# A change to a kernel

A Trainium2 kernel in raw Bass. Each change is traced through the code before it is run; then its result is given, and at the end why.

## The inputs

From the reference program:

~~~python
D_MODEL = 1024
BATCH = 1
SEQ = 256
DEPTH = 2
CHUNK = 64
N_MIXERS = 2
N_HEADS = 16
HEAD_DIM = D_MODEL // N_HEADS
IDX_HEADS = 8
IDX_DIM = 64
TOPK_MAX = 256
Q_BLOCK = 128
ATTN_SPLITS = (D_MODEL, 2 * D_MODEL, 3 * D_MODEL,
               3 * D_MODEL + IDX_HEADS * IDX_DIM,
               3 * D_MODEL + IDX_HEADS * IDX_DIM + IDX_DIM)
ATTN_PROJ = 3 * D_MODEL + IDX_HEADS * IDX_DIM + IDX_DIM + IDX_HEADS
SSM_WIDTH = D_MODEL
SSM_GROUP = 16
SSM_GROUPS = SSM_WIDTH // SSM_GROUP
SSM_STATE = 64
SSM_GROUP_BLOCK = 16
D_FF = 2816
CONV_WIDTH = 3
EPS = 1e-6
kernel_name = 'hybrid_dsa_s5_convffn_adaln'
_drawn_inputs = setup_inputs
def setup_inputs(seed: int = 0) -> dict:
    key = jax.random.key(seed)
    ks = jax.random.split(key, 24)
    f32 = jnp.float32
    n_attn = (DEPTH + 1) // 2
    n_ssm = DEPTH // 2
    G, P, GS = SSM_GROUPS, SSM_STATE, SSM_GROUP
    def nrm(k, shape, std):
        return std * jax.random.normal(k, shape, f32)
    lam_im_base = math.pi * jnp.arange(P, dtype=f32)
    return {
        'x': nrm(ks[0], (BATCH, SEQ, D_MODEL), 1.0),
        'c': nrm(ks[1], (BATCH, D_MODEL), 1.0),
        'mod_w': nrm(ks[2], (DEPTH, D_MODEL, 6 * D_MODEL), 0.5 * D_MODEL ** -0.5),
        'mod_b': nrm(ks[3], (DEPTH, 6 * D_MODEL), 0.02),
        'norm_mix_g': 1.0 + nrm(ks[4], (DEPTH, D_MODEL), 0.02),
        'norm_ffn_g': 1.0 + nrm(ks[5], (DEPTH, D_MODEL), 0.02),
        'attn_w_in': nrm(ks[6], (n_attn, D_MODEL, ATTN_PROJ), D_MODEL ** -0.5),
        'attn_w_out': nrm(ks[7], (n_attn, D_MODEL, D_MODEL), D_MODEL ** -0.5),
        'ssm_w_in': nrm(ks[8], (n_ssm, D_MODEL, SSM_WIDTH), D_MODEL ** -0.5),
        'ssm_lam_re': -0.5 + nrm(ks[9], (n_ssm, G, P), 0.01),
        'ssm_lam_im': lam_im_base + nrm(ks[10], (n_ssm, G, P), 0.01),
        'ssm_log_dt': jax.random.uniform(ks[11], (n_ssm, G), f32,
                                         minval=math.log(1e-3), maxval=math.log(1e-1)),
        'ssm_b_re': nrm(ks[12], (n_ssm, G, P, GS), (2.0 * GS) ** -0.5),
        'ssm_b_im': nrm(ks[13], (n_ssm, G, P, GS), (2.0 * GS) ** -0.5),
        'ssm_c_re': nrm(ks[14], (n_ssm, G, GS, P), 0.5),
        'ssm_c_im': nrm(ks[15], (n_ssm, G, GS, P), 0.5),
        'ssm_d': nrm(ks[16], (n_ssm, G, GS), 1.0),
        'ssm_w_glu': nrm(ks[17], (n_ssm, SSM_WIDTH, 2 * D_MODEL), SSM_WIDTH ** -0.5),
        'ffn_w_up': nrm(ks[18], (DEPTH, D_MODEL, 2 * D_FF), D_MODEL ** -0.5),
        'ffn_conv_w': nrm(ks[19], (DEPTH, CONV_WIDTH, 2 * D_FF), CONV_WIDTH ** -0.5),
        'ffn_conv_b': nrm(ks[20], (DEPTH, 2 * D_FF), 0.02),
        'ffn_w_down': nrm(ks[21], (DEPTH, D_FF, D_MODEL), D_FF ** -0.5),
        'final_g': 1.0 + nrm(ks[22], (D_MODEL,), 0.02),
    }
def setup_inputs(seed=0):
    import zlib
    import numpy as np
    out = dict(_drawn_inputs(seed))
    spreads = {}
    factors = {'norm_mix_g': 2.717,
     'norm_ffn_g': 6.643,
     'ssm_lam_re': 200.0,
     'ffn_conv_b': 7.192,
     'final_g': 24.568,
     'ssm_lam_im': 64.0,
     'ssm_log_dt': 64.0,
     'ssm_b_re': 64.0,
     'ssm_b_im': 64.0,
     'ssm_c_re': 64.0,
     'ssm_c_im': 64.0}
    for name, (base, spread) in spreads.items():
        noise = np.random.default_rng([zlib.crc32(name.encode()), seed]).standard_normal(out[name].shape)
        drawn = base * np.exp(spread * noise) if base else spread * noise
        out[name] = __import__('jax').numpy.asarray(drawn.astype(out[name].dtype))
    for name, factor in factors.items():
        out[name] = (out[name] * factor).astype(out[name].dtype)
    return out
~~~

## The kernel

This version passes the check below. Parts that the changes do not touch are left out, as marked.

~~~python
from contextlib import ExitStack
import numpy as np
import concourse.bass as bass
from concourse import mybir
from concourse.bass import ds
F32 = mybir.dt.float32
F32R = mybir.dt.float32r
ALU = mybir.AluOpType
ACT = mybir.ActivationFunctionType
AX = mybir.AxisListType
P = 128
D = 1024
KT = D // P
T = 256
HEADS, HD = 16, 64
PAIRS = HEADS // 2
IH = 8
KEEP = T // 4
FF = 2816
FT = FF // P
EPS = 1e-6
RAW, SPL = 6, 3
N_IN = 30
N_OUT = KT
N_FFN = 3 * FT
N_SIN = KT
N_GLU = 2 * KT
W_IN = 0
W_OUT = W_IN + N_IN
W_FFN0 = W_OUT + N_OUT
W_SIN = W_FFN0 + N_FFN
W_GLU = W_SIN + N_SIN
W_FFN1 = W_GLU + N_GLU
N_SLOTS = W_FFN1 + N_FFN
S_KI, S_WI, S_QI, S_Q, S_K, S_V = 0, 1, 2, 6, 14, 22
CH = 6 * D // 512
MS = 4
LCH = 4
NJ = T // LCH
PR = 32
TWO_PI = 6.283185307179586
ROUND = 12582912.0
C1, C2 = 6.28125, 0.0019350051879882812
C3 = TWO_PI - C1 - C2
NEG = -3.0e38
TAKEN = -3.3e38
MASKED = -1.0e30
PRM = ["lr", "li", "ldt", "dt", "th", "mag", "sin", "cos", "are", "aim", "cre", "cim", "rho", "frac",
       "t0", "t1", "t2", "t3"]
PRM_IN = 3
def build(nc, t):
    with ExitStack() as ctx:
        def sb(name, shape, dt=F32):
            return ctx.enter_context(nc.sbuf_tensor(name, shape, dt))
        def sem(name):
            return ctx.enter_context(nc.semaphore(name))
# ... lines 57 to 69 left out
        ident = sb("ident", [P, P])
        ones = sb("ones", [P, P])
        craw = sb("craw", [P, KT])
        cond = sb("cond", [P, KT])
        prm = sb("prm", [P, len(PRM), PR])
        conv = sb("conv", [P, 2, 4, 2 * FT])
        modc = sb("modc", [P, 2 * 48])
        modb = sb("modb", [P, 2 * 48])
        gains = sb("gains", [P, 5, KT])
# ... lines 79 to 82 left out
        jrow = sb("jrow", [P, NJ])
        slope = sb("slope", [P, HEADS])
        epsc = sb("epsc", [P, 1])
        zrow = sb("zrow", [1, 512], mybir.dt.bfloat16)
        tmp = tmp8[:].rearrange("p (k t) -> p k t", k=KT)
        def carve(cursor, n):
            a = arena[:, cursor[0]:cursor[0] + n]
            cursor[0] += n
            return a
# ... lines 92 to 107 left out
        ATT_END = cur[0]
# ... lines 109 to 137 left out
        def pr(name):
            return prm[:, PRM.index(name), :]
        acc = ctx.enter_context(nc.psum_tensor("acc", [P, 4, 512], F32))
        up = ctx.enter_context(nc.psum_tensor("up", [P, 2, 512], F32))
        gv = ctx.enter_context(nc.psum_tensor("gv", [P, 512], F32))
        misc = ctx.enter_context(nc.psum_tensor("misc", [P, 512], F32))
# ... lines 144 to 146 left out
        prm_in = sem("prm_in")
        early_in = sem("early_in")
# ... lines 149 to 151 left out
        x_in = sem("x_in")
# ... lines 153 to 157 left out
        cols_done = sem("cols_done")
        mod_col = sem("mod_col")
# ... lines 160 to 190 left out
        N_PRM, N_EARLY, N_SMALL = 2, 5, 4
        N_SSM = 4
        block = ctx.enter_context(nc.Block())
        @block.sync
        def _(sp_):
            def load_w(n, i=0, free=True):
                if free:
                    sp_.wait_ge(lo_ready, n + RAW * i - RAW + 1)
                sp_.dma_start(raw[:, n % RAW, :], t["w"][n + RAW * i, :, :]).then_inc(w_loaded[n % RAW], 16)
            def load_m(c, i=0):
                for s in range(MS):
                    if not (isinstance(c, int) and isinstance(i, int) and c + i == 0):
                        sp_.wait_ge(mod_used, (c + i - 1) * MS + s + 1)
                    sp_.dma_start(mraw[:, s, :], t["mw"][(c + i) * MS + s, :, :]).then_inc(m_loaded[s], 16)
            sp_.dma_start(craw[:], t["cond"]).then_inc(cond_in, 16)
            load_m(0)
            for s in range(3 * MS):
                sp_.dma_start(early[:, s, :], t["mw"][MS + s, :, :]).then_inc(m_early[s], 16)
            for n in range(RAW):
                load_w(n, free=False)
            for dst, name in ((conv[:], "conv"), (dcol[:], "dcol"), (slope[:], "slope"), (ndist, "ndist")):
                sp_.dma_start(dst, t[name]).then_inc(small_in, 16)
            load_m(4)
            with sp_.Fori(0, 4) as i:
                for n in range(RAW, 2 * RAW):
                    load_w(n, i)
            for n in range(W_OUT, W_OUT + RAW):
                load_w(n)
            with sp_.Fori(0, 7) as i:
                load_m(5, i)
            load_w(W_OUT + 6)
            load_w(W_OUT + 7)
            for n in range(W_FFN0, W_FFN0 + RAW):
                load_w(n)
            load_m(CH)
            with sp_.Fori(0, 9) as i:
                for n in range(W_FFN0 + RAW, W_FFN0 + 2 * RAW):
                    load_w(n, i)
                load_m(CH + 1, i)
            for n in range(W_FFN0 + 10 * RAW, W_FFN0 + 11 * RAW):
                load_w(n)
            load_m(2 * CH - 2)
            for n in range(W_SIN, W_SIN + 3):
                load_w(n)
            load_m(2 * CH - 1)
            first = W_SIN + 3
            loops = (N_SLOTS - first) // RAW
            with sp_.Fori(0, loops) as i:
                for n in range(first, first + RAW):
                    load_w(n, i)
            for n in range(first + RAW * loops, N_SLOTS):
                load_w(n)
            for m in range(KT):
                sp_.wait_ge(fin_ready, m + 1)
                sp_.dma_start(t["out"][:, m, :], tmp[:, m, :]).then_inc(out_done, 16)
            sp_.wait_ge(out_done, 16 * KT)
        @block.tensor
        def _(pe):
            def three(out, n, cols, xh, xl, first, last, skip=False):
                w_h, w_l = whi[:, n % SPL, cols:cols + P], wlo[:, n % SPL, cols:cols + P]
                pe.matmul(out, w_h, xh, start=first, stop=False, skip_group_check=skip)
                pe.matmul(out, w_h, xl, start=False, stop=False, skip_group_check=skip)
                return pe.matmul(out, w_l, xh, start=False, stop=last, skip_group_check=skip)
            def project(out, n, i=0, phase=None):
                pe.wait_ge(lo_ready, n + RAW * i + 1)
                for k in range(KT):
                    if phase is not None:
                        pe.wait_ge(act_lo, KT * phase + k + 1)
                    mm = three(out, n, k * P, hh[:, k, :], hl[:, k, :], k == 0, k == KT - 1)
                mm.then_inc(slot_used, 1)
            def gemv(c, i=0):
                if not (isinstance(i, int) and c + i == 0):
                    pe.wait_ge(gm_ready, c + i)
                for s in range(MS):
                    src = mraw[:, s, :]
                    if c == 0:
                        pe.wait_ge(m_loaded[s], 16)
                    elif c < 4:
                        src = early[:, (c - 1) * MS + s, :]
                        pe.wait_ge(m_early[(c - 1) * MS + s], 16)
                    else:
                        pe.wait_ge(m_loaded[s], 16 * (c + i - 2))
                    for kk in range(2):
                        k = 2 * s + kk
                        j = k % 4
                        mm = pe.matmul(gv[32 * j:32 * j + 1, :], cond[:, k:k + 1], src[:, kk * 512:kk * 512 + 512],
                                       start=(k < 4), stop=(k >= 4))
                    mm.then_inc(mod_used, 1)
            def columns(c, i=0):
                pe.wait_ge(gm_ready, c + i + 1)
                if not (isinstance(i, int) and c + i == 0):
                    pe.wait_ge(mod_col, c + i)
                for q in range(4):
                    mm = pe.matmul(misc[:, q:q + 1], gm[:, q * P:(q + 1) * P], ones[:, 0:1], start=True, stop=True)
                mm.then_inc(cols_done, 1)
            def open_bank(bank):
                pe.matmul(bank, zrow[:, 0:P], zrow[:], start=True, stop=True, skip_group_check=True)
            def project_two(outs, n, phase, opened=False):
                pe.wait_ge(lo_ready, n + 2)
                for k in range(KT):
                    pe.wait_ge(act_lo, KT * phase + k + 1)
                    for j in range(2):
                        mm = three(outs[j], n + j, k * P, hh[:, k, :], hl[:, k, :], k == 0 and not opened,
                                   k == KT - 1, skip=True)
                        if k == KT - 1:
                            mm.then_inc(slot_used, 1)
            def norm(n, chunks, spread):
                pe.wait_ge(gm_ready, chunks)
                for k in range(KT):
                    pe.wait_ge(sq_ready, KT * n + k + 1)
                    mm = pe.matmul(gv[32 * (k % 4):32 * (k % 4) + 1, 0:T], ones[:, 0:1], tmp[:, k, :],
                                   start=(k < 4), stop=(k >= 4))
                mm.then_inc(ssum, 1)
                pe.wait_ge(sum_row, n + 1)
                pe.wait_ge(mod_col, chunks)
                for h in range(2):
                    mm = pe.matmul(misc[:, 4 + h:5 + h], gm[:, h * P:(h + 1) * P], ones[:, 0:1], start=True, stop=True)
                mm.then_inc(csum, 1)
                for h in range(2):
                    pe.wait_ge(diag_ready, 2 * n + h + 1)
                    mm = pe.matmul(spread[:, h * P:(h + 1) * P], ones[:], diag[:, h, :], start=True, stop=True)
                mm.then_inc(rstd_ready, 1)
            pe.wait_ge(set_up, 2)
            pe.wait_ge(cond_ready, 1)
            gemv(0)
            gemv(1)
            pe.wait_ge(early_in, 16 * N_EARLY)
            columns(0)
            columns(1)
            norm(0, 2, up[:, 0, 0:T])
            gemv(2)
            gemv(3)
            columns(2)
            columns(3)
            for n in range(RAW):
                if n >= 2:
                    pe.wait_ge(qkv_ready, n - 1)
                if n == 0:
                    project_two((up[:, 0, 0:T], up[:, 1, 0:T]), 0, 0)
                elif n > 1:
                    project(up[:, n % 2, 0:T], n)
            pe.wait_ge(qkv_ready, RAW)
            for qt in range(2):
                mm = pe.transpose(misc[:, qt * P:(qt + 1) * P], qkv[:, S_WI, qt * P:(qt + 1) * P], ident[:])
            mm.then_inc(idx_done, 1)
            for step, (qt, keys) in enumerate(((1, T), (0, P))):
                if step:
                    pe.wait_ge(idx_relu, 1)
# ... lines 339 to 351 left out
            with pe.Fori(0, PAIRS // 2) as i:
                def scores(a):
                    pe.wait_ge(stage_ready, 3 * (2 * i + a + 1))
                    pe.wait_ge(act_lo, KT + 2 * i + a - 1)
                    for e in range(2):
                        r = HD * e
                        pe.matmul(acc[:, 2 * a + e, 0:T], stage[r:r + HD, a, 0, P:T], stage[r:r + HD, a, 1, :],
                                  start=True, stop=True)
                        pe.matmul(acc[:, 2 * a + e, T:T + P], stage[r:r + HD, a, 0, 0:P], stage[r:r + HD, a, 1, 0:P],
                                  start=True, stop=True)
                    for kt in range(2):
                        mm = pe.transpose(acc[:, 2 * a + kt, 384:512], stage[:, a, 2, kt * P:(kt + 1) * P], ident[:])
                    mm.then_inc(s_done, 1)
                def turn(a):
                    pe.wait_ge(p_ready, 4 * (2 * i + a + 1))
                    if a:
                        pe.wait_ge(tr_out, 2 * i + 1)
                    for e in range(2):
                        for b, src in ((0, T), (1, 0), (2, P)):
                            mm = pe.transpose(up[:, e, b * P:(b + 1) * P], sp[:, a, e, src:src + P], ident[:])
                    mm.then_inc(tr_done, 1)
                def values(a):
                    pe.wait_ge(tr_out, 2 * i + a + 1)
                    for e in range(2):
                        o = acc[HD * e:HD * e + HD, 2 * a, :]
                        pe.matmul(o[:, 0:T], vsb[:, a, 0, HD * e:HD * e + HD], pt[:, a, e, 0:T], start=True, stop=False)
                        mm = pe.matmul(o[:, P:T], vsb[:, a, 1, HD * e:HD * e + HD], pt[:, a, e, T:T + P],
                                       start=False, stop=True)
                    mm.then_inc(pv_done, 1)
                scores(0)
                scores(1)
                gemv(4, 2 * i)
                turn(0)
                columns(4, 2 * i)
                gemv(5, 2 * i)
                turn(1)
                values(0)
                columns(5, 2 * i)
                values(1)
            for m in range(KT):
                if m >= 4:
                    pe.wait_ge(x_upd, m - 3)
                project(acc[:, (m + 1) % 4, 0:T], W_OUT + m, phase=1 if m == 0 else None)
            norm(1, CH, misc[:, T:2 * T])
            def ffn_phase(layer, base, phase):
                def up_step(par, n_v, i=0):
                    project(up[:, par, 0:T], n_v, i)
                    project(up[:, par, T:2 * T], n_v + 1, i)
                def down_step(par, n, i, s, last=False):
                    pe.wait_ge(lo_ready, n + RAW * i + 1)
                    pe.wait_ge(a_lo, FT * layer + s + 1)
                    for m in range(KT):
                        mm = three(acc[:, m // 2, (m % 2) * T:(m % 2 + 1) * T], n, m * P, ah[:, par, :], al[:, par, :],
                                   False, last, skip=True)
                        if last and m % 2 and m < KT - 1:
                            mm.then_inc(fold_done, 1)
                    mm.then_inc(slot_used, 1)
                open_bank(up[:, 0, :])
                project_two((up[:, 0, 0:T], up[:, 0, T:2 * T]), base, phase, opened=True)
                up_step(1, base + 2)
                for b in range(4):
                    open_bank(acc[:, b, :])
                with pe.Fori(0, 10) as i:
                    if layer == 0:
                        gemv(CH, i)
                    for h in range(2):
                        n = base + 4 + 3 * h
                        down_step(h, n, i, 2 * i + h)
                        pe.wait_ge(conv_s, 4 * (FT * layer + 2 * i + h + 1))
                        up_step(h, n + 1, i)
                        if layer == 0 and h == 0:
                            columns(CH, i)
                if layer == 0:
                    gemv(2 * CH - 2)
                down_step(0, base + 64, 0, 20)
                if layer == 0:
                    columns(2 * CH - 2)
                    gemv(2 * CH - 1)
                down_step(1, base + 65, 0, 21, last=True)
                if layer == 0:
                    columns(2 * CH - 1)
            ffn_phase(0, W_FFN0, 2)
            norm(2, 2 * CH, misc[:, T:2 * T])
            pe.wait_ge(pw, PW_K)
            for mt in range(KT):
                for q in range(4):
                    pair = mt * 4 + q
                    for r in range(2):
                        mm = pe.matmul(up[32 * q:32 * q + 32, mt // 4, (mt % 4) * P:(mt % 4 + 1) * P],
                                       bpow[:, r, pair, LCH - 1, :], cpow[:, :, r, pair * 32:pair * 32 + 32],
                                       start=(r == 0), stop=(r == 1))
            mm.then_inc(k_done, 1)
            pe.wait_ge(mod_col, 2 * CH)
            def transpose_b(mt):
                if mt:
                    pe.wait_ge(bt_act, mt)
                    pe.wait_ge(bt_dve, mt)
                for r, bank in ((0, gv), (1, misc)):
                    for q in range(4):
                        mm = pe.transpose(bank[:, q * P:(q + 1) * P], bpow_r[:, r, (4 * mt + q) * P:(4 * mt + q + 1) * P],
                                          ident[:])
                mm.then_inc(bt_done, 1)
            def stack_u(mt):
                pe.wait_ge(u_ready, mt + 1)
                for q in range(4):
                    for l in range(LCH):
                        mm = pe.matmul(acc[32 * l:32 * l + 32, mt % 2, T + q * NJ:T + (q + 1) * NJ],
                                       ident[:, 32 * q:32 * q + 32], u[:, mt, :, l], start=True, stop=True)
                mm.then_inc(st_done, 1)
            def inject(mt):
                pe.wait_ge(bt_act, mt + 1)
                pe.wait_ge(bt_dve, mt + 1)
                pe.wait_ge(st_ready, mt + 1)
                if mt >= 2:
                    pe.wait_ge(v_read, 2 * mt - 2)
                for r in range(2):
                    for q in range(4):
                        c = (4 * mt + q) * P
                        mm = pe.matmul(acc[:, 2 + mt % 2, (2 * q + r) * NJ:(2 * q + r + 1) * NJ],
                                       bpow_r[:, r, c:c + P], ust[:, mt % 2, q, :], start=True, stop=True)
                mm.then_inc(v_done, 1)
            def lags(mt):
                if mt == 0:
                    pe.wait_ge(k_out, 4)
                if mt >= 2:
                    pe.wait_ge(yv_ready, mt - 1)
                y = up[:, mt % 2, 0:T].rearrange("p (j l) -> p j l", l=LCH)
                for lag in range(LCH):
                    pe.matmul(y[:, :, lag:LCH], kbd[:, mt, lag, :], u[:, mt, :, 0:LCH - lag],
                              start=(lag == 0), stop=False, skip_group_check=True)
# ... lines 482 to 518 left out
            pe.wait_ge(set_up, 3)
            norm(3, 2 * CH, misc[:, T:2 * T])
            ffn_phase(1, W_FFN1, 5)
            norm(4, 2 * CH, misc[:, T:2 * T])
        @block.scalar
        def _(act):
            def split_hi(n, i=0, ring=True):
                act.wait_ge(w_loaded[n % RAW], 16 * (n // RAW + 1 + i))
                if ring:
                    act.wait_ge(slot_used, n + RAW * i - SPL + 1)
                act.activation(whi[:, n % SPL, :], raw[:, n % RAW, :], ACT.Copy).then_inc(hi_ready, 1)
            def row_out(c, i=0):
                act.wait_ge(mod_used, MS * (c + i + 1))
                if not (isinstance(i, int) and c + i == 0):
                    act.wait_ge(cols_done, c + i)
                act.activation(gm[:], gv[:], ACT.Copy).then_inc(gm_ready, 1)
            def square(norm, k):
                if norm == 0:
                    if k % 2 == 0:
                        act.wait_ge(x_in, 64)
                else:
                    act.wait_ge(x_upd, KT * (norm - 1) + k + 1)
                act.activation(tmp[:, k, :], x[:, k, :], ACT.Square).then_inc(sq_ready, 1)
            def root(norm):
                act.wait_ge(ssum, norm + 1)
                act.wait_ge(cols_done, 2 if norm == 0 else CH if norm == 1 else 2 * CH)
                act.activation(gm[:, 0:T], gv[:, 0:T], ACT.Copy).then_inc(sum_row, 1)
                act.wait_ge(csum, norm + 1)
                act.activation(rt[:], misc[:, 4:6], ACT.Sqrt, scale=1.0 / D, bias=epsc[:, 0:1]).then_inc(rt_ready, 1)
            def norm_hi(norm, phase, sh):
                for k in range(KT):
                    act.wait_ge(hp_ready, KT * norm + k + 1)
                    act.activation(hh[:, k, :], tmp[:, k, :], ACT.Identity, bias=modc[:, sh + k:sh + k + 1]).then_inc(act_hi, 1)
            act.wait_ge(cond_in, 16)
            act.activation(cond[:], craw[:], ACT.Silu).then_inc(cond_ready, 1)
            act.wait_ge(prm_in, 16 * N_PRM)
            act.activation(pr("dt"), pr("ldt"), ACT.Exp).then_inc(prm_a, 1)
            act.wait_ge(prm_v, 1)
# ... lines 557 to 559 left out
            act.activation(pr("cos"), pr("t3"), ACT.Sin).then_inc(prm_a, 1)
            row_out(0)
            row_out(1)
            for k in range(KT):
                square(0, k)
            act.wait_ge(early_in, 16 * N_EARLY)
            root(0)
            row_out(2)
            act.wait_ge(prm_v, PRM_TAB)
            act.activation(tab, tab, ACT.Sin, scale=TWO_PI * (1 - 2 ** -23)).then_inc(tab_ready, 1)
            row_out(3)
            for n in range(SPL):
                split_hi(n, ring=False)
            act.wait_ge(mod_col, 4)
            norm_hi(0, 0, 8)
            for n in range(RAW):
                act.wait_ge(slot_used, n + 1)
                act.activation(qkv[:, n, :], up[:, n % 2, 0:T], ACT.Copy).then_inc(qkv_ready, 1)
                split_hi(n + SPL)
            for step, keys in enumerate((T, P)):
                act.wait_ge(idx_done, step + 2)
                if step:
                    act.wait_ge(idx_acc, 8)
                act.activation(rbuf[:, :, :, 0:keys], acc[:].rearrange("p b (h t) -> p b h t", h=2)[:, :, :, 0:keys],
                               ACT.Relu, scale=HD ** -0.5).then_inc(idx_relu, 1)
            with act.Fori(1, N_IN // RAW) as i:
# ... lines 586 to 589 left out
            with act.Fori(0, PAIRS // 2) as i:
# ... lines 591 to 597 left out
                def turned(a):
                    act.wait_ge(tr_done, 2 * i + a + 1)
                    act.activation(pt[:, a, :, :], up[:, :, 0:384], ACT.Copy).then_inc(tr_out, 1)
                def out_hi(a):
                    act.wait_ge(pv_done, 2 * i + a + 1)
                    act.activation(hh_f[:, ds((2 * i + a) * T, T)], acc[:, 2 * a, 0:T], ACT.Copy).then_inc(act_hi, 1)
                row_out(4, 2 * i)
                turned(0)
                row_out(5, 2 * i)
                turned(1)
                out_hi(0)
                out_hi(1)
            for m in range(KT):
                square(1, m)
                split_hi(W_OUT + m + SPL)
            root(1)
            norm_hi(1, 2, 24)
            def ffn_phase(layer, base):
                def chain_a(par, s, need):
                    act.wait_ge(slot_used, need)
                    for e in range(2):
                        act.activation(cb[:, par, e, :], up[:, par, e * T:(e + 1) * T], ACT.Identity,
                                       scale=conv[:, layer, 2, ds(s + e * FT, 1)],
                                       bias=conv[:, layer, 3, ds(s + e * FT, 1)]).then_inc(tap, 1)
                def chain_b(par, s, cnt, down_used=None):
                    act.wait_ge(conv_s, 4 * (cnt + 1))
                    act.activation(sg[:, par, :], cb[:, par, 1, :], ACT.Silu).then_inc(sg_ready, 1)
                    act.wait_ge(am, cnt + 1)
                    if down_used is not None:
                        act.wait_ge(slot_used, down_used)
                    act.activation(ah[:, par, :], ab[:, par, :], ACT.Copy).then_inc(a_hi, 1)
                off = FT * layer
                chain_a(0, 0, base + 2)
                split_hi(base + 3)
                chain_b(0, 0, off)
                split_hi(base + 4)
                split_hi(base + 5)
                with act.Fori(0, 10) as i:
                    for h in range(2):
                        par = 1 - h
                        chain_a(par, 2 * i + 1 + h, base + 4 + 3 * h + RAW * i)
                        if layer == 0 and h == 0:
                            row_out(CH, i)
                        split_hi(base + 6 + 3 * h, i)
                        chain_b(par, 2 * i + 1 + h, off + 2 * i + 1 + h, base + 2 + 3 * h + RAW * i)
                        split_hi(base + 7 + 3 * h, i)
                        split_hi(base + 8 + 3 * h, i)
                chain_a(1, FT - 1, base + 64)
                if layer == 0:
                    row_out(2 * CH - 2)
                chain_b(1, FT - 1, off + FT - 1, base + 62)
                if layer == 0:
                    split_hi(base + 66)
                    row_out(2 * CH - 1)
                    split_hi(base + 67)
            act.wait_ge(small_in, 16 * N_SMALL)
            ffn_phase(0, W_FFN0)
            for k in range(KT):
                square(2, k)
            root(2)
# ... lines 658 to 666 left out
            def gelu(mt):
                act.wait_ge(yv_ready, mt + 1)
                act.activation(yg[:, mt, :], yv[:, mt % 2, :], ACT.Gelu_apprx_tanh).then_inc(yg_ready, 1)
            def hi(mt):
                act.wait_ge(yg_ready, mt + 1)
                act.activation(hh[:, mt, :], yg[:, mt, :], ACT.Copy).then_inc(act_hi, 1)
# ... lines 673 to 708 left out
        def _(dve):
            def split_lo(n, i=0):
                dve.wait_ge(hi_ready, n + RAW * i + 1)
                dve.tensor_tensor(wlo[:, n % SPL, :], raw[:, n % RAW, :], whi[:, n % SPL, :].bitcast(F32),
                                  ALU.subtract).then_inc(lo_ready, 1)
            def col_out(c, i=0):
                dve.wait_ge(cols_done, c + i + 1)
                dve.tensor_tensor(modc[:, ds(4 * (c + i), 4)], misc[:, 0:4], modb[:, ds(4 * (c + i), 4)],
                                  ALU.add).then_inc(mod_col, 1)
            def scale_columns(norm, sc):
                dve.wait_ge(mod_col, (sc + 8) // 4)
                dve.scalar_tensor_tensor(amul[:, norm, :], modc[:, sc:sc + KT], 1.0, gains[:, norm, :],
                                         ALU.add, ALU.mult).then_inc(amul_ready, 1)
            def normalise(norm):
                dve.wait_ge(rt_ready, norm + 1)
                dve.reciprocal(rt[:], rt[:]).then_inc(ri_norm, 1)
                dve.wait_ge(ri_norm, norm + 1)
                for h in range(2):
                    dve.tensor_scalar(diag[:, h, :], ident[:], rt[:, h:h + 1], None, ALU.mult).then_inc(diag_ready, 1)
            def scaled(norm, k, spread=misc[:, T:2 * T]):
                dve.scalar_tensor_tensor(tmp[:, k, :], x[:, k, :], amul[:, norm, k:k + 1], spread,
                                         ALU.mult, ALU.mult).then_inc(hp_ready, 1)
            def low_in(k, phase, sh):
                dve.wait_ge(act_hi, KT * phase + k + 1)
                dve.scalar_tensor_tensor(hl[:, k, :], tmp[:, k, :], modc[:, sh + k:sh + k + 1],
                                         hh[:, k, :].bitcast(F32), ALU.add, ALU.subtract).then_inc(act_lo, 1)
            def norm_out(norm, phase, sh):
                dve.wait_ge(amul_ready, norm + 1)
                dve.wait_ge(rstd_ready, norm + 1)
                scaled(norm, 0)
                scaled(norm, 1)
                for k in range(KT):
                    low_in(k, phase, sh)
                    if k + 2 < KT:
                        scaled(norm, k + 2)
# ... lines 744 to 746 left out
            def step(ins):
                ins.then_inc(prm_v, 1)
                np_[0] += 1
                dve.wait_ge(prm_v, np_[0])
# ... lines 751 to 790 left out
            step(dve.tensor_tensor(ang, pr("frac").unsqueeze(2).broadcast_to(shape),
                                   jrow[:].unsqueeze(1).broadcast_to(shape), ALU.mult))
            step(dve.tensor_scalar(tsin, ffn[:], ROUND, -ROUND, ALU.add, ALU.add))
            dve.wait_ge(early_in, 16 * N_EARLY)
            col_out(0)
            step(dve.tensor_tensor(tsin, ffn[:], tsin, ALU.subtract))
            col_out(1)
            scale_columns(0, 0)
            step(dve.tensor_scalar(ffn[:], ffn[:], 0.25, None, ALU.add))
# ... lines 800 to 805 left out
            for k in range(KT):
                scaled(0, k, up[:, 0, 0:T])
            col_out(2)
            col_out(3)
            split_lo(0)
            split_lo(1)
            for k in range(KT):
                low_in(k, 0, 8)
                if k == 3:
                    split_lo(2)
            for n in range(RAW):
                split_lo(n + SPL)
            dve.wait_ge(idx_done, 1)
            dve.tensor_scalar(wit, misc[:, 0:T].rearrange("p (q n) -> p q n", q=2)[:, :, 0:IH], float(IH) ** -0.5, None,
                              ALU.mult).then_inc(wit_ready, 1)
            dve.wait_ge(wit_ready, 1)
            for step, (qt, keys, off) in enumerate(((1, T, 0), (0, P, T))):
                dve.wait_ge(idx_relu, step + 1)
                for h in range(IH):
                    r = rbuf[:, h % 4, h // 4, 0:keys]
                    out = scr[:, off:off + keys]
                    if h == 0:
                        dve.tensor_scalar(out, r, wit[:, qt, h:h + 1], None, ALU.mult).then_inc(idx_acc, 1)
                    else:
                        dve.wait_ge(idx_acc, step * 8 + h)
                        dve.scalar_tensor_tensor(out, r, wit[:, qt, h:h + 1], out, ALU.mult, ALU.add).then_inc(idx_acc, 1)
# ... lines 832 to 850 left out
            with dve.Fori(0, PAIRS // 2) as i:
# ... lines 852 to 867 left out
                    dve.wait_ge(ri_ready, 2 * i + a + 1)
                    for e in range(2):
                        dve.tensor_scalar(sp[:, a, e, 0:T], sp[:, a, e, 0:T], ri[:, a, e:e + 1], None,
                                          ALU.mult).then_inc(p_ready, 1)
                        dve.tensor_scalar(sp[:, a, e, T:T + P], sp[:, a, e, T:T + P], ri[:, a, 2 + e:3 + e], None,
                                          ALU.mult).then_inc(p_ready, 1)
                col_out(4, 2 * i)
                for a in range(2):
                    if a == 1:
                        col_out(5, 2 * i)
                    dve.wait_ge(act_hi, KT + 2 * i + a + 1)
                    dve.tensor_tensor(hl_f[:, ds((2 * i + a) * T, T)], acc[:, 2 * a, 0:T],
                                      hh_f[:, ds((2 * i + a) * T, T)].bitcast(F32), ALU.subtract).then_inc(act_lo, 1)
            scale_columns(1, 32)
            dve.wait_ge(mod_col, CH)
            def residual(psum, k, gate):
                dve.scalar_tensor_tensor(x[:, k, :], psum, modc[:, gate + k:gate + k + 1], x[:, k, :],
                                         ALU.mult, ALU.add).then_inc(x_upd, 1)
# ... lines 886 to 893 left out
            def ffn_phase(layer, base):
                def conv_rest(par, s, cnt):
                    dve.wait_ge(tap, 2 * (cnt + 1))
                    for back in range(2):
                        for e in range(2):
                            if back:
                                dve.wait_ge(conv_s, 4 * cnt + e + 1)
                            w = conv[:, layer, 1 - back, ds(s + e * FT, 1)]
                            dve.scalar_tensor_tensor(cb[:, par, e, 1 + back:T], up[:, par, e * T:e * T + T - 1 - back], w,
                                                     cb[:, par, e, 1 + back:T], ALU.mult, ALU.add).then_inc(conv_s, 1)
                def gate(par, cnt):
                    dve.wait_ge(sg_ready, cnt + 1)
                    dve.tensor_tensor(ab[:, par, :], sg[:, par, :], cb[:, par, 0, :], ALU.mult).then_inc(am, 1)
                def low(par, cnt):
                    dve.wait_ge(a_hi, cnt + 1)
                    dve.tensor_tensor(al[:, par, :], ab[:, par, :], ah[:, par, :].bitcast(F32),
                                      ALU.subtract).then_inc(a_lo, 1)
                off = FT * layer
                conv_rest(0, 0, off)
                split_lo(base + 3)
                gate(0, off)
                low(0, off)
                split_lo(base + 4)
                split_lo(base + 5)
                with dve.Fori(0, 10) as i:
                    for h in range(2):
                        par = 1 - h
                        cnt = off + 2 * i + 1 + h
                        conv_rest(par, 2 * i + 1 + h, cnt)
                        split_lo(base + 6 + 3 * h, i)
                        gate(par, cnt)
                        low(par, cnt)
                        if layer == 0 and h == 1:
                            col_out(CH, i)
                        split_lo(base + 7 + 3 * h, i)
                        split_lo(base + 8 + 3 * h, i)
                conv_rest(1, FT - 1, off + FT - 1)
                gate(1, off + FT - 1)
                low(1, off + FT - 1)
                if layer == 0:
                    col_out(2 * CH - 2)
                    split_lo(base + 66)
                    split_lo(base + 67)
                for k in range(KT):
                    if k < KT - 2:
                        dve.wait_ge(fold_done, 3 * layer + k // 2 + 1)
                    else:
                        dve.wait_ge(slot_used, base + N_FFN)
                    residual(acc[:, k // 2, (k % 2) * T:(k % 2 + 1) * T], k, 48 * layer + 40)
            ffn_phase(0, W_FFN0)
            col_out(2 * CH - 1)
            scale_columns(2, 48)
            scale_columns(3, 48 + 32)
            normalise(2)
            split_lo(W_SIN + 2)
            norm_out(2, 3, 56)
            dve.wait_ge(k_done, 1)
# ... lines 951 to 977 left out
            def skip(mt):
                dve.wait_ge(y_done, mt + 1)
                if mt >= 2:
                    dve.wait_ge(yg_ready, mt - 1)
                dve.scalar_tensor_tensor(yv[:, mt % 2, :], ffn[:, mt * T:(mt + 1) * T], dcol[:, mt:mt + 1],
                                         up[:, mt % 2, 0:T], ALU.mult, ALU.add).then_inc(yv_ready, 1)
            def low(mt):
                dve.wait_ge(act_hi, 4 * KT + mt + 1)
                dve.tensor_tensor(hl[:, mt, :], yg[:, mt, :], hh[:, mt, :].bitcast(F32),
                                  ALU.subtract).then_inc(act_lo, 1)
            for m in range(KT + 2):
                if m < KT:
                    split_lo(W_SIN + m + SPL)
                    dve.wait_ge(bt_done, m + 1)
                    dve.tensor_copy(bpow_r[:, 1, m * 512:(m + 1) * 512], misc[:]).then_inc(bt_dve, 1)
                if 1 <= m <= KT:
                    turn_in(m - 1)
# ... lines 995 to 1012 left out
            dve.wait_ge(rstd_ready, 5)
            for k in range(KT):
                dve.scalar_tensor_tensor(tmp[:, k, :], x[:, k, :], gains[:, 4, k:k + 1], misc[:, T:2 * T],
                                         ALU.mult, ALU.mult).then_inc(fin_ready, 1)
        @block.gpsimd
        def _(pool):
            for dst, name in ((prm[:, 0:PRM_IN, :], "prm"), (jrow[:], "jrow")):
                pool.dma_start(dst, t[name]).then_inc(prm_in, 16)
            for dst, name in ((modb[:], "modb"), (ones[:], "ones"), (ident[:], "ident"), (gains[:], "gains"),
                              (epsc[:], "epsc")):
                pool.dma_start(dst, t[name]).then_inc(early_in, 16)
            for k in range(0, KT, 2):
                pool.dma_start(x[:, k:k + 2, :], t["x"][:, k:k + 2, :]).then_inc(x_in, 16)
            pool.wait_ge(qkv_ready, N_IN)
            for a in range(2):
                for j, s in enumerate((S_Q, S_K, S_V)):
                    pool.tensor_copy(stage[:, a, j, :], qkv[:, s + a, :]).then_inc(stage_ready, 1)
            with pool.Fori(1, PAIRS // 2) as i:
                for a in range(2):
# ... lines 1032 to 1035 left out
            def step(ins):
                ins.then_inc(pw, 1)
                cnt[0] += 1
                pool.wait_ge(pw, cnt[0])
            def wide(name):
                return pr(name).unsqueeze(2).broadcast_to([P, PR, 32])
            def w3(a):
                return a.rearrange("p (n c) -> p n c", c=32)
            def b_at(k):
                return bpow[:, :, :, LCH - 1 - k, :]
            def c_at(k):
                return cpow[:, k].rearrange("p r (n c) -> p r n c", c=32)
            def times(dst, src, re, im, minus_im):
                ops = (ALU.subtract, ALU.add) if not minus_im else (ALU.add, ALU.subtract)
                step(pool.tensor_tensor(w3(t1), src[:, 0], wide(re), ALU.mult))
                step(pool.tensor_tensor(w3(t2), src[:, 1], wide(im), ALU.mult))
                step(pool.tensor_tensor(dst[:, 0], w3(t1), w3(t2), ops[0]))
                step(pool.tensor_tensor(w3(t1), src[:, 1], wide(re), ALU.mult))
                step(pool.tensor_tensor(w3(t2), src[:, 0], wide(im), ALU.mult))
                step(pool.tensor_tensor(dst[:, 1], w3(t1), w3(t2), ops[1]))
            pool.wait_ge(act_lo, 16)
            for ri_, name in ((0, "b_re"), (1, "b_im")):
# ... lines 1058 to 1068 left out
            assert cnt[0] == PW_K
            pool.wait_ge(mod_used, 2 * CH * MS)
            pool.memset(mraw[:].rearrange("p a b -> p (a b)"), 0.0).then_inc(kz, 1)
            pool.wait_ge(k_done, 1)
# ... lines 1073 to 1090 left out
PRM_SIN = 18
PRM_STEPS = 35
PRM_TAB = PRM_STEPS + 6
PW_K = 4 * 6 + 1 + 3 * 6
PW_ALL = PW_K + 6
def _weights(a):
    k, m = a.shape
    return a.reshape(k // P, P, m // P, P).transpose(2, 1, 0, 3).reshape(m // P, P, k * P // P)
def _ffn_weights(up, down):
    u, d = _weights(up), down.reshape(FT, P, D)
    order = [u[0], u[FT], u[1], u[FT + 1]]
    for s in range(2, FT):
        order += [d[s - 2], u[s], u[FT + s]]
    return order + [d[FT - 2], d[FT - 1]]
def _columns(a):
    a = a.reshape(*a.shape[:-1], a.shape[-1] // P, P)
    return np.moveaxis(a, -1, 0)
def _pairs(a):
    return a.reshape(PR, 2, 64).transpose(1, 2, 0).reshape(P, PR)
def _blocks(a):
    out = np.zeros((2, 64, PR, 2, 16), a.dtype)
    v = a.reshape(PR, 2, 64, 16)
    for g in range(2):
        out[g, :, :, g, :] = v[:, g].transpose(1, 0, 2)
    return out.reshape(P, 1024)
# ... lines 1116 to 1158 left out
def kernel(**inputs):
# ... lines 1160 to 1164 left out
    for name, a in layout(given).items():
        a = np.ascontiguousarray(a)
        arrays[f"in_{name}"] = a
        tensors[name] = nc.dram_tensor(f"in_{name}", a.shape, mybir.dt.from_np(a.dtype), kind="ExternalInput").ap()
    tensors["out"] = nc.dram_tensor("out_0", (P, KT, T), F32, kind="ExternalOutput").ap()
# ... lines 1170 to 1174 left out
~~~

## The check

Each version is built for the chip and then run in the instruction-level simulator with its race detector on. The run must end, and the outputs must be finite and agree with the reference within bounds. A version can fail by a data race, a semaphore race, a deadlock, NaN or inf, wrong values, a read of memory that it has not written, or a refusal by the build. The simulator fills memory that was never written with NaN and refuses most reads of bytes that still belong to an earlier tile.

## Change 1, to the kernel above

~~~diff
--- before.py
+++ after.py
@@ -35,6 +35,7 @@
 S_KI, S_WI, S_QI, S_Q, S_K, S_V = 0, 1, 2, 6, 14, 22
 CH = 6 * D // 512
 MS = 4
+C_PROJ, C_ATT, C_FFN = 4, 6, 14
 LCH = 4
 NJ = T // LCH
 PR = 32
@@ -203,7 +204,14 @@
                         sp_.wait_ge(mod_used, (c + i - 1) * MS + s + 1)
                     sp_.dma_start(mraw[:, s, :], t["mw"][(c + i) * MS + s, :, :]).then_inc(m_loaded[s], 16)
             sp_.dma_start(craw[:], t["cond"]).then_inc(cond_in, 16)
+            for dst, name in ((prm[:, 0:PRM_IN, :], "prm"), (jrow[:], "jrow")):
+                sp_.dma_start(dst, t[name]).then_inc(prm_in, 16)
             load_m(0)
+            for dst, name in ((modb[:], "modb"), (ones[:], "ones"), (ident[:], "ident"), (gains[:], "gains"),
+                              (epsc[:], "epsc")):
+                sp_.dma_start(dst, t[name]).then_inc(early_in, 16)
+            for k in range(0, KT, 2):
+                sp_.dma_start(x[:, k:k + 2, :], t["x"][:, k:k + 2, :]).then_inc(x_in, 16)
             for s in range(3 * MS):
                 sp_.dma_start(early[:, s, :], t["mw"][MS + s, :, :]).then_inc(m_early[s], 16)
             for n in range(RAW):
@@ -211,28 +219,28 @@
             for dst, name in ((conv[:], "conv"), (dcol[:], "dcol"), (slope[:], "slope"), (ndist, "ndist")):
                 sp_.dma_start(dst, t[name]).then_inc(small_in, 16)
             load_m(4)
+            load_m(5)
+            load_m(6)
             with sp_.Fori(0, 4) as i:
                 for n in range(RAW, 2 * RAW):
                     load_w(n, i)
             for n in range(W_OUT, W_OUT + RAW):
                 load_w(n)
             with sp_.Fori(0, 7) as i:
-                load_m(5, i)
+                load_m(C_ATT + 1, i)
             load_w(W_OUT + 6)
             load_w(W_OUT + 7)
             for n in range(W_FFN0, W_FFN0 + RAW):
                 load_w(n)
-            load_m(CH)
+            load_m(C_FFN)
             with sp_.Fori(0, 9) as i:
                 for n in range(W_FFN0 + RAW, W_FFN0 + 2 * RAW):
                     load_w(n, i)
-                load_m(CH + 1, i)
+                load_m(C_FFN + 1, i)
             for n in range(W_FFN0 + 10 * RAW, W_FFN0 + 11 * RAW):
                 load_w(n)
-            load_m(2 * CH - 2)
             for n in range(W_SIN, W_SIN + 3):
                 load_w(n)
-            load_m(2 * CH - 1)
             first = W_SIN + 3
             loops = (N_SLOTS - first) // RAW
             with sp_.Fori(0, loops) as i:
@@ -329,6 +337,12 @@
                     project_two((up[:, 0, 0:T], up[:, 1, 0:T]), 0, 0)
                 elif n > 1:
                     project(up[:, n % 2, 0:T], n)
+                if n in (3, 5):
+                    gemv(C_PROJ + n // 4)
+                if n == 4:
+                    columns(C_PROJ)
+            columns(C_PROJ + 1)
+            pe.wait_ge(mod_col, C_ATT)
             pe.wait_ge(qkv_ready, RAW)
             for qt in range(2):
                 mm = pe.transpose(misc[:, qt * P:(qt + 1) * P], qkv[:, S_WI, qt * P:(qt + 1) * P], ident[:])
@@ -380,19 +394,19 @@
                     mm.then_inc(pv_done, 1)
                 scores(0)
                 scores(1)
-                gemv(4, 2 * i)
+                gemv(C_ATT, 2 * i)
                 turn(0)
-                columns(4, 2 * i)
-                gemv(5, 2 * i)
+                columns(C_ATT, 2 * i)
+                gemv(C_ATT + 1, 2 * i)
                 turn(1)
                 values(0)
-                columns(5, 2 * i)
+                columns(C_ATT + 1, 2 * i)
                 values(1)
             for m in range(KT):
                 if m >= 4:
                     pe.wait_ge(x_upd, m - 3)
                 project(acc[:, (m + 1) % 4, 0:T], W_OUT + m, phase=1 if m == 0 else None)
-            norm(1, CH, misc[:, T:2 * T])
+            norm(1, C_FFN, misc[:, T:2 * T])
             def ffn_phase(layer, base, phase):
                 def up_step(par, n_v, i=0):
                     project(up[:, par, 0:T], n_v, i)
@@ -413,25 +427,17 @@
                     open_bank(acc[:, b, :])
                 with pe.Fori(0, 10) as i:
                     if layer == 0:
-                        gemv(CH, i)
+                        gemv(C_FFN, i)
                     for h in range(2):
                         n = base + 4 + 3 * h
                         down_step(h, n, i, 2 * i + h)
                         pe.wait_ge(conv_s, 4 * (FT * layer + 2 * i + h + 1))
                         up_step(h, n + 1, i)
                         if layer == 0 and h == 0:
-                            columns(CH, i)
-                if layer == 0:
-                    gemv(2 * CH - 2)
+                            columns(C_FFN, i)
                 down_step(0, base + 64, 0, 20)
-                if layer == 0:
-                    columns(2 * CH - 2)
-                    gemv(2 * CH - 1)
                 down_step(1, base + 65, 0, 21, last=True)
-                if layer == 0:
-                    columns(2 * CH - 1)
             ffn_phase(0, W_FFN0, 2)
-            norm(2, 2 * CH, misc[:, T:2 * T])
             pe.wait_ge(pw, PW_K)
             for mt in range(KT):
                 for q in range(4):
@@ -441,7 +447,7 @@
                                        bpow[:, r, pair, LCH - 1, :], cpow[:, :, r, pair * 32:pair * 32 + 32],
                                        start=(r == 0), stop=(r == 1))
             mm.then_inc(k_done, 1)
-            pe.wait_ge(mod_col, 2 * CH)
+            norm(2, 2 * CH, misc[:, T:2 * T])
             def transpose_b(mt):
                 if mt:
                     pe.wait_ge(bt_act, mt)
@@ -541,7 +547,7 @@
                 act.activation(tmp[:, k, :], x[:, k, :], ACT.Square).then_inc(sq_ready, 1)
             def root(norm):
                 act.wait_ge(ssum, norm + 1)
-                act.wait_ge(cols_done, 2 if norm == 0 else CH if norm == 1 else 2 * CH)
+                act.wait_ge(cols_done, 2 if norm == 0 else C_FFN if norm == 1 else 2 * CH)
                 act.activation(gm[:, 0:T], gv[:, 0:T], ACT.Copy).then_inc(sum_row, 1)
                 act.wait_ge(csum, norm + 1)
                 act.activation(rt[:], misc[:, 4:6], ACT.Sqrt, scale=1.0 / D, bias=epsc[:, 0:1]).then_inc(rt_ready, 1)
@@ -576,6 +582,8 @@
                 act.wait_ge(slot_used, n + 1)
                 act.activation(qkv[:, n, :], up[:, n % 2, 0:T], ACT.Copy).then_inc(qkv_ready, 1)
                 split_hi(n + SPL)
+                if n in (3, 5):
+                    row_out(C_PROJ + n // 4)
             for step, keys in enumerate((T, P)):
                 act.wait_ge(idx_done, step + 2)
                 if step:
@@ -601,9 +609,9 @@
                 def out_hi(a):
                     act.wait_ge(pv_done, 2 * i + a + 1)
                     act.activation(hh_f[:, ds((2 * i + a) * T, T)], acc[:, 2 * a, 0:T], ACT.Copy).then_inc(act_hi, 1)
-                row_out(4, 2 * i)
+                row_out(C_ATT, 2 * i)
                 turned(0)
-                row_out(5, 2 * i)
+                row_out(C_ATT + 1, 2 * i)
                 turned(1)
                 out_hi(0)
                 out_hi(1)
@@ -637,18 +645,15 @@
                         par = 1 - h
                         chain_a(par, 2 * i + 1 + h, base + 4 + 3 * h + RAW * i)
                         if layer == 0 and h == 0:
-                            row_out(CH, i)
+                            row_out(C_FFN, i)
                         split_hi(base + 6 + 3 * h, i)
                         chain_b(par, 2 * i + 1 + h, off + 2 * i + 1 + h, base + 2 + 3 * h + RAW * i)
                         split_hi(base + 7 + 3 * h, i)
                         split_hi(base + 8 + 3 * h, i)
                 chain_a(1, FT - 1, base + 64)
-                if layer == 0:
-                    row_out(2 * CH - 2)
                 chain_b(1, FT - 1, off + FT - 1, base + 62)
                 if layer == 0:
                     split_hi(base + 66)
-                    row_out(2 * CH - 1)
                     split_hi(base + 67)
             act.wait_ge(small_in, 16 * N_SMALL)
             ffn_phase(0, W_FFN0)
@@ -815,6 +820,9 @@
                     split_lo(2)
             for n in range(RAW):
                 split_lo(n + SPL)
+                if n == 4:
+                    col_out(C_PROJ)
+            col_out(C_PROJ + 1)
             dve.wait_ge(idx_done, 1)
             dve.tensor_scalar(wit, misc[:, 0:T].rearrange("p (q n) -> p q n", q=2)[:, :, 0:IH], float(IH) ** -0.5, None,
                               ALU.mult).then_inc(wit_ready, 1)
@@ -871,10 +879,10 @@
                                           ALU.mult).then_inc(p_ready, 1)
                         dve.tensor_scalar(sp[:, a, e, T:T + P], sp[:, a, e, T:T + P], ri[:, a, 2 + e:3 + e], None,
                                           ALU.mult).then_inc(p_ready, 1)
-                col_out(4, 2 * i)
+                col_out(C_ATT, 2 * i)
                 for a in range(2):
                     if a == 1:
-                        col_out(5, 2 * i)
+                        col_out(C_ATT + 1, 2 * i)
                     dve.wait_ge(act_hi, KT + 2 * i + a + 1)
                     dve.tensor_tensor(hl_f[:, ds((2 * i + a) * T, T)], acc[:, 2 * a, 0:T],
                                       hh_f[:, ds((2 * i + a) * T, T)].bitcast(F32), ALU.subtract).then_inc(act_lo, 1)
@@ -924,14 +932,13 @@
                         gate(par, cnt)
                         low(par, cnt)
                         if layer == 0 and h == 1:
-                            col_out(CH, i)
+                            col_out(C_FFN, i)
                         split_lo(base + 7 + 3 * h, i)
                         split_lo(base + 8 + 3 * h, i)
                 conv_rest(1, FT - 1, off + FT - 1)
                 gate(1, off + FT - 1)
                 low(1, off + FT - 1)
                 if layer == 0:
-                    col_out(2 * CH - 2)
                     split_lo(base + 66)
                     split_lo(base + 67)
                 for k in range(KT):
@@ -941,7 +948,6 @@
                         dve.wait_ge(slot_used, base + N_FFN)
                     residual(acc[:, k // 2, (k % 2) * T:(k % 2 + 1) * T], k, 48 * layer + 40)
             ffn_phase(0, W_FFN0)
-            col_out(2 * CH - 1)
             scale_columns(2, 48)
             scale_columns(3, 48 + 32)
             normalise(2)
@@ -1016,13 +1022,6 @@
                                          ALU.mult, ALU.mult).then_inc(fin_ready, 1)
         @block.gpsimd
         def _(pool):
-            for dst, name in ((prm[:, 0:PRM_IN, :], "prm"), (jrow[:], "jrow")):
-                pool.dma_start(dst, t[name]).then_inc(prm_in, 16)
-            for dst, name in ((modb[:], "modb"), (ones[:], "ones"), (ident[:], "ident"), (gains[:], "gains"),
-                              (epsc[:], "epsc")):
-                pool.dma_start(dst, t[name]).then_inc(early_in, 16)
-            for k in range(0, KT, 2):
-                pool.dma_start(x[:, k:k + 2, :], t["x"][:, k:k + 2, :]).then_inc(x_in, 16)
             pool.wait_ge(qkv_ready, N_IN)
             for a in range(2):
                 for j, s in enumerate((S_Q, S_K, S_V)):
~~~

### Trace

1. The diff, hunk by hunk.
- Constants: `C_PROJ, C_ATT, C_FFN = 4, 6, 14`.
- Sync head: `prm`, `jrow`, `modb`, `ones`, `ident`, `gains`, `epsc` and `x` loads move from gpsimd to sync (`prm_in`, `early_in`, `x_in`).
- Sync body: `load_m(5)` and `load_m(6)` are added before the weight `Fori`. The later loads become `C_ATT + 1`, `C_FFN` and `C_FFN + 1`. `load_m(2 * CH - 2)` and `load_m(2 * CH - 1)` go.
- PE projection loop: `gemv(4)` after n=3, `columns(4)` after n=4, `gemv(5)` after n=5, then `columns(5)` and a `mod_col` wait. These touch `gv`, `misc`, `mraw` and `mod_used`.
- PE attention, norm(1) and FFN: chunk indices shift, and the two tail chunks go.
- PE: `norm(2, ...)` moves behind the `k_done` matmuls and replaces the `mod_col` wait.
- ACT: `root` waits on `C_FFN`. `row_out(4)` and `row_out(5)` come at n=3 and n=5, after `split_hi(n + SPL)`. Later indices shift and the tail ones go.
- DVE: `col_out(4)` at n=4, `col_out(5)` after the loop. Later indices shift and the tail ones go.
- gpsimd: the initial loads are removed.

2. Chunk coverage. Chunks 0-3 are early, 4-5 run in the projection, and 6+2i with 7+2i for i=0..3 give 6..13. 14+i for i=0..9 gives 14..23. That is 24 = 2·CH chunks, each once. The sync `load_m` calls are 0, 4, 5, 6, then `load_m(7, i)` for i=0..6 giving 7..13, then 14, then `load_m(15, i)` for i=0..8 giving 15..23. Complete, with 1 to 3 loaded into `early`.

3. Load counts for `gemv`. For c ≥ 4 the wait is `m_loaded[s]` ≥ 16·(c+i−2). Chunk 4 is the second load into `mraw`, 32; chunk 5 the third, 48; chunk 6 the fourth, 64. All agree with the load order. `gemv(C_ATT, 2 * i)` takes the last branch since c=6. Closed.

4. Moved loads on sync. Totals are unchanged: `prm_in` 2·16, `early_in` 5·16, `x_in` 4·16=64. None of them has a wait in front, since `load_m(0)` skips its wait when `c + i == 0`. The destinations have no earlier user. Each consumer waits for the full total. Closed.

5. Does the sync queue still reach the weights in time? After weights 0..5 and the small loads the order is `load_m(4)`, `load_m(5)`, `load_m(6)`, then `load_w(6)` as the first trip of the `Fori`. The waits are:
- `load_m(4)`: `mod_used` ≥ 13..16, met by `gemv(3)`.
- `load_m(5)`: `mod_used` ≥ 17..20, met by `gemv(4)`.
- `load_m(6)`: `mod_used` ≥ (6−1)·4+s+1 = 21..24, met only by `gemv(5)`.
So weight 6 cannot be issued before at least the first increment of `gemv(5)`.

6. PE by hand. n=0 runs `project_two`, so `slot_used` becomes 2. n=2 waits `qkv_ready` ≥ 1, n=3 waits ≥ 2. Then `gemv(4)` waits `gm_ready` ≥ 4, which `row_out(3)` gave before the projections, and `m_loaded[s]` ≥ 32. It runs and `mod_used` reaches 20. n=4 waits `qkv_ready` ≥ 3, projects with `lo_ready` ≥ 5, and `slot_used` becomes 5. Then `columns(4)` does `pe.wait_ge(gm_ready, c + i + 1)`, that is `gm_ready` ≥ 5. Only `row_out(4)` supplies the fifth increment.

7. ACT by hand. Before the loop, `split_hi` handled 0, 1, 2.
- n=0: `slot_used` ≥ 1, copy, `split_hi(3)`.
- n=1: copy, `split_hi(4)`.
- n=2: `slot_used` ≥ 3, copy, `split_hi(5)`. These three use weights loaded before any `load_m(4)`.
- n=3: `slot_used` ≥ 4, copy (`qkv_ready` 4), then `split_hi(6)`. Its wait is `w_loaded[6 % 6]` ≥ 16·(6//6+1+0) = 32. One load of slot 0 has happened, so the value is 16. The second comes from `load_w(6)`.
- Only after that comes `if n in (3, 5): row_out(C_PROJ + n // 4)`, which is `row_out(4)` at n=3.

8. Does that close a cycle? ACT at `split_hi(6)` waits for `load_w(6)`. Sync cannot reach `load_w(6)`, because `load_m(6)` waits for `mod_used` ≥ 21. `mod_used` is 20 until PE runs `gemv(5)`, which follows n=5. PE stands at `columns(4)`, waiting for `gm_ready` ≥ 5. That increment is ACT's `row_out(4)`, behind `split_hi(6)`. The cycle is ACT → sync → PE → ACT.

9. Can another source break it? `w_loaded` is incremented only in `load_w` on sync, and the sync block is printed in full. `mod_used` is incremented only in `gemv`, and `gm_ready` only in `row_out`. Even if `columns(4)` were passed, `gemv(5)` itself waits `gm_ready` ≥ 5. The left-out ACT lines 557-559 lie before the loop and before `row_out(0)`, among parameter steps; a stray `gm_ready` increment there would upset the passing counts. No escape is visible.

10. In the old order, `load_m(4)` needed only `gemv(3)`, and `load_m(5)` stood behind the first weight `Fori` and the W_OUT loads. Nothing in the projection then waited for a later chunk, so this cycle did not exist.

11. DVE agrees. `split_lo(6)` at n=3 waits `hi_ready` ≥ 7 and stops. gpsimd waits `qkv_ready` ≥ 30 and stops.

12. Is anything wrong met before the stall? `gemv(4)` writes `gv` after `gm_ready` ≥ 4, so `row_out(3)` has finished reading it. `load_m(5)` overwrites `mraw[:, s]` only after the matching `mod_used` 17..20, which is attached to the matmul itself. `load_m(4)` overwrites chunk 0 data long since consumed. `gemv(4)` reads `mraw` after `m_loaded[s]` ≥ 32, full counts of one outstanding DMA per semaphore. No race or unwritten read appears there.

13. The moved `norm(2)`. The K matmuls write `up` after `down_step(1, ...)` waited `a_lo` for s=21, which follows DVE's `conv_rest(1, FT - 1)` and ACT's `chain_a`. Both readers of `up` have finished. DVE meets `k_done` only after `norm_out(2)`, and PE posts `k_done` before `norm(2)`, so no cycle arises. The new `norm(2)` waits `mod_col` ≥ 24, which covers the removed wait. The order of `transpose_b` against the `misc` spread lies in left-out lines. All of this is past the stall.

14. Weighing. The only fault found is the cycle of steps 5 to 8. It depends on no timing: `load_m(6)` needs `gemv(5)`, `gemv(5)` needs `row_out(4)`, and `row_out(4)` stands behind `split_hi(6)`, which needs the weight queued behind `load_m(6)`. The forecast is a deadlock in the first projection group, on every schedule.

Verdict before the run: it deadlocks (chance of passing: 2 in 100).

### Result

The version deadlocked.

~~~text
DeadlockException: Deadlock detected!
simulate(): machine quiescent with 17 timeline(s) still parked — deadlock:
  core 0 I-107: parked on SemWait { wait: SyncWait { sync_type: semaphore, id: 135, ant_name: Some("mod_used"), wait_mode: sem_ge_imm, wait_value: Some(21), wait_reg: None }, receive_overhead_ns: 0 }
  core 0 I-3541: parked on SemWait { wait: SyncWait { sync_type: semaphore, id: 122, ant_name: Some("w_loaded0"), wait_mode: sem_ge_imm, wait_value: Some(32), wait_reg: None }, receive_overhead_ns: 4 }
  core 0 I-4519: parked on SemWait { wait: SyncWait { sync_type: semaphore, id: 132, ant_name: Some("hi_ready"), wait_mode: sem_ge_imm, wait_value: Some(7), wait_reg: None }, receive_overhead_ns: 7 }
  core 0 I-5535: parked on SemWait { wait: SyncWait { sync_type: semaphore, id: 152, ant_name: Some("qkv_ready"), wait_mode: sem_ge_imm, wait_value: Some(30), wait_reg: None }, receive_overhead_ns: 35 }
[cut]
~~~

## Trying a fix

Steps 5 to 8 found it: sync is parked on `mod_used` 21 in `load_m(6)`, ACT on `w_loaded0` 32 in `split_hi(6)`, DVE on `hi_ready` 7 behind it. `load_m(6)` must stand behind the weight loop, so that weight 6 does not wait for `gemv(5)`.

~~~diff
--- before.py
+++ after.py
@@ -221,8 +221,8 @@
             load_m(4)
             load_m(5)
-            load_m(6)
             with sp_.Fori(0, 4) as i:
                 for n in range(RAW, 2 * RAW):
                     load_w(n, i)
+            load_m(6)
             for n in range(W_OUT, W_OUT + RAW):
                 load_w(n)
~~~

`load_m(5)` needs only `gemv(4)`, which uses no weight past 3, so `load_w(6)` now follows and ACT reaches `row_out(4)`. `gemv(5)` then precedes `load_m(6)`, and chunk 6 remains the fourth load, 64 in `m_loaded`. Chunk 7 still waits for `gemv(6)`. The remaining risk lies behind the first stall: the moved `norm(2)` and its `misc` spread beside left-out lines. The counts of the later chunks agree, so a pass is likely. Chance of passing: 86 in 100.

The patched version passed the check.

The run confirms that the stall is gone and that nothing behind it fails, though the patched version was not run on a chip. The patch cures the fault. It gives up only the early place of `load_m(6)` ahead of weights 6 to 29. "must stand behind the weight loop" is too strong: by the printed waits, `row_out(4)` put ahead of `split_hi(6)` would also open the ring; no run tested that.

## Why change 1 failed

The rule comes from the code: each queue runs its waits in order, so a load with a back-pressure wait holds up every load queued behind it. Before the change, the only load with a back-pressure wait in front of weight 6 was `load_m(4)`, which needed only `gemv(3)`, and `gemv(3)` comes before the projections. A chip would hang too (not run); the Trainium skill's page "Debugging Trainium Hangs" names unsatisfiable semaphore waits as a cause.

The trace in hindsight. The forecast of a deadlock was right, and steps 5 to 8 decided it. Step 9's claim that only `gemv` raises `mod_used` and only `row_out` raises `gm_ready` rested partly on left-out lines; the parked 21 supports the first. Step 13 left the `misc` order after `norm(2)` open; the moved `norm(2)` also stands in the patched version, which passed, so the simulator raised no objection there.

To carry over. When a prefetch with a back-pressure wait is put ahead of other loads on one in-order DMA-issuing queue, follow the increment it needs through every engine and check that none of them first waits for a load queued behind it.
